# A change to a kernel

A Trainium2 kernel in raw Bass. Each change is traced through the code before it is run; then its result is given, and at the end why.

## The inputs

From the reference program:

~~~python
D_MODEL = 1024
BATCH = 1
SEQ = 512
DEPTH = 2
EPS = 1e-6
NEG_INF = -1e30
RET_HEADS = 4
RET_DK = 128
RET_DV = 128
RET_CHUNK = 128
RET_ROPE_BASE = 10000.0
SG_GROUPS = 4
SG_DIM = 128
SG_CHUNK = 128
DIL_PAIRS = ((128, 1), (512, 4), (2048, 16))
DIL_HEADS = 4
DIL_HD = 128
DIL_BLOCK = 128
N_DIL = 3
RET_KW = RET_HEADS * RET_DK
RET_W = RET_HEADS * RET_DV
SG_W = SG_GROUPS * SG_DIM
DIL_W = DIL_HEADS * DIL_HD
BRANCH_W = 512
N_BRANCH = 3
D_FF = ((8 * D_MODEL + 3 * 256 - 1) // (3 * 256)) * 256
IN_SPLITS = (RET_KW, RET_KW, RET_W, RET_W, SG_W, SG_W,
             N_DIL * DIL_W, N_DIL * DIL_W, N_DIL * DIL_W, N_BRANCH * D_MODEL)
N_IN = 10752
kernel_name = "hybrid_retention_gmlp_dilated_attention_trunk"
_drawn_inputs = setup_inputs
def setup_inputs(seed: int = 0) -> dict:
    key = jax.random.key(seed)
    ks = jax.random.split(key, 16)
    f32 = jnp.float32
    nrm = lambda k, shape: jax.random.normal(k, shape, f32)
    x = nrm(ks[0], (BATCH, SEQ, D_MODEL))
    g_mix = 1.0 + 0.02 * nrm(ks[1], (DEPTH, D_MODEL))
    w_in = nrm(ks[2], (DEPTH, D_MODEL, N_IN)) * D_MODEL ** -0.5
    ret_norm_g = 1.0 + 0.02 * nrm(ks[3], (DEPTH, RET_W))
    sg_ln_g = 1.0 + 0.02 * nrm(ks[4], (DEPTH, SG_W))
    sg_ln_b = 0.02 * nrm(ks[5], (DEPTH, SG_W))
    sg_w = nrm(ks[6], (DEPTH, SG_GROUPS, SG_CHUNK, SG_CHUNK)) * SG_CHUNK ** -0.5
    sg_b = 1.0 + 0.02 * nrm(ks[7], (DEPTH, SG_GROUPS, SG_CHUNK))
    dil_q_norm_g = 1.0 + 0.02 * nrm(ks[8], (DEPTH, DIL_HD))
    dil_k_norm_g = 1.0 + 0.02 * nrm(ks[9], (DEPTH, DIL_HD))
    w_branch = nrm(ks[10], (DEPTH, N_BRANCH, BRANCH_W, D_MODEL)) * BRANCH_W ** -0.5
    w_o = nrm(ks[11], (DEPTH, D_MODEL, D_MODEL)) * D_MODEL ** -0.5
    g_ffn = 1.0 + 0.02 * nrm(ks[12], (DEPTH, D_MODEL))
    w_gate_up = nrm(ks[13], (DEPTH, D_MODEL, 2 * D_FF)) * D_MODEL ** -0.5
    w_down = nrm(ks[14], (DEPTH, D_FF, D_MODEL)) * D_FF ** -0.5
    return {"x": x, "g_mix": g_mix, "w_in": w_in, "ret_norm_g": ret_norm_g,
            "sg_ln_g": sg_ln_g, "sg_ln_b": sg_ln_b, "sg_w": sg_w, "sg_b": sg_b,
            "dil_q_norm_g": dil_q_norm_g, "dil_k_norm_g": dil_k_norm_g,
            "w_branch": w_branch, "w_o": w_o, "g_ffn": g_ffn,
            "w_gate_up": w_gate_up, "w_down": w_down}
def setup_inputs(seed=0):
    import zlib
    import numpy as np
    out = dict(_drawn_inputs(seed))
    spreads = {}
    factors = {'ret_norm_g': 6.644,
     'sg_ln_g': 8.0,
     'sg_ln_b': 7.469,
     'sg_b': 5.884,
     'dil_q_norm_g': 8.0,
     'dil_k_norm_g': 8.0,
     'g_ffn': 2.948}
    for name, (base, spread) in spreads.items():
        noise = np.random.default_rng([zlib.crc32(name.encode()), seed]).standard_normal(out[name].shape)
        drawn = base * np.exp(spread * noise) if base else spread * noise
        out[name] = jnp.asarray(drawn.astype(out[name].dtype))
    for name, factor in factors.items():
        out[name] = (out[name] * factor).astype(out[name].dtype)
    return out
~~~

## The kernel

This version passes the check below. Parts that the changes do not touch are left out, as marked.

~~~python
from contextlib import ExitStack
import numpy as np
import concourse.bass as bass
from concourse import mybir
P = 128
D_MODEL = 1024
SEQ = 512
DEPTH = 2
EPS = 1e-6
HEADS = 4
N_GROUP = 3
D_FF = 2816
KT = D_MODEL // P
BLK = SEQ // P
FF_HALF = D_FF // P // 2
DILATIONS = ((128, 1), (512, 4), (2048, 16))
ROPE_BASE = 10000.0
NEG = -1e30
SCALE = float(P) ** -0.5
RAW_SLOTS = 3
PART_SLOTS = 3
ALU = mybir.AluOpType
ACT = mybir.ActivationFunctionType
AX_X = mybir.AxisListType.X
# ... lines 25 to 31 left out
        t += [("v", h, g) for g in range(N_GROUP)]
    for h in range(HEADS):
        t += [("rq", h), ("rk", h), ("rv", h), ("rg", h)]
    def gated(branch):
        out = []
        for n in range(0, KT, 2):
            out += [("gate", branch, n), ("gate", branch, n + 1), ("proj", branch, n), ("proj", branch, n + 1)]
        return out
    t += gated(2)
    t += [("sv", c) for c in range(HEADS)] + [("su", c) for c in range(HEADS)]
    t += gated(0) + gated(1)
    t += [("wo", n) for n in range(KT)]
    for half in range(2):
        for j in range(FF_HALF):
            t += [("fgate", half, j), ("fup", half, j)]
        t += [("down", half, n) for n in range(KT)]
    return t
TILES = tiles_of_layer()
AT = {t: i for i, t in enumerate(TILES)}
def blocks_of_tiles():
    out, n = [], 0
    for t in TILES:
        k = 4 if t[0] == "proj" else FF_HALF if t[0] == "down" else KT
        out.append([((n + i) // 8, (n + i) % 8, i) for i in range(k)])
        n += k
    assert n % 8 == 0
    return out, n // 8
BLOCKS, SLABS = blocks_of_tiles()
STRIDE = 16 * SLABS
FIRST_USE = {s: min(i for i, b in enumerate(BLOCKS) if any(x[0] == s for x in b)) for s in range(SLABS)}
LAST_BLOCK = {b[0]: (i, b) for i, bs in enumerate(BLOCKS) for b in bs}
PART_SLOT = [s % PART_SLOTS for s in range(SLABS - PART_SLOTS)] + list(range(PART_SLOTS))
SLOT_BEFORE = [next((u for u in range(s - 1, -1, -1) if PART_SLOT[u] == PART_SLOT[s]), SLABS - PART_SLOTS + s)
               for s in range(SLABS)]
SPLIT_AHEAD = 2
SECOND_SLAB_AT = 4
PROJECTION_EVENTS = []
for _i, _bs in enumerate(BLOCKS):
    PROJECTION_EVENTS += [("slab", b[0]) for b in _bs[:-1] if LAST_BLOCK[b[0]] == (_i, b)] + [(_i,)]
SCALED_ROLES = {"rq", "rk", "v", "rv", "sv", "rg", "su", "gate", "fgate"}
ACTIVATED_ROLES = {"sv", "rg", "su", "gate", "fgate"}
PHASES = 4
assert DILATIONS[0] == (P, 1) and SEQ == PHASES * P
assert all(d % PHASES == 0 and w >= SEQ for w, d in DILATIONS[1:])
SCORE_BLOCKS = [(0, b, kb) for b in range(BLK) for kb in range(max(b - 1, 0), b + 1)]
SCORE_BLOCKS += [(g, r, r) for g in range(1, N_GROUP) for r in range(PHASES)]
UNIT_OF_GROUP = {0: (0, 1), 1: (2,), 2: (3,)}
UNITS = [[n for n, (g, b, _) in enumerate(SCORE_BLOCKS) if UNIT_OF_GROUP[g][b // 2 if g == 0 else 0] == u]
         for u in range(4)]
def rows_of_unit(u):
    out = []
    for n in UNITS[u]:
        g, b, _ = SCORE_BLOCKS[n]
        if out and out[-1][:2] == (g, b):
            out[-1] = (g, b, out[-1][2], out[-1][3] + 1)
        else:
            out.append((g, b, n, 1))
    return out
def mask_of(g, n):
    return {0: 2 - n, 1: 1, 2: 2}[g]
SPATIAL_MASK = 3
def schedule():
    pre = {i: [] for i in range(len(TILES))}
    post = {i: [] for i in range(len(TILES))}
    for h in range(HEADS):
        t = AT["k", h, 0]
        for j in range(N_GROUP):
            post[t + j] += [("square", "ck", h, j), ("split_sq", "ck", h, j)]
            pre[t + (2, 4, 4)[j]] += [("rowstat", "ck", h, j), ("rowstd", "ck", h, j)]
            post[t + 3 + j] += [("rowinv", "ck", h, j), ("rowscale", "ck", h, j)]
            post[t + 3 + j] += [("square", "cq", h, j)]
            pre[t + 4 + j] += [("stat", "cq", h, j)]
            if j > 0:
                pre[t + 7 + j] += [("vtrans", "v", h, j)]
        pre[t + 6] += [("rstd", "cq", h)]
        pre[t + 7] += [("scores", h, 0), ("scores", h, 1), ("expo", h, 0), ("vtrans", "v", h, 0)]
        pre[t + 8] += [("scores", h, 2), ("scores", h, 3), ("expo", h, 1)]
# ... lines 109 to 117 left out
        if h == 0:
            post[t] += [("weigh", HEADS - 1)]
        post[t + 1] += [("rotate", "rk", h)]
        pre[t + 3] += [("vtrans", "rv", h)] + [("rscore", h, m) for m in range(2)]
        pre[t + 4] += [("rscore", h, m) for m in range(2, BLK)]
        pre[t + 6] += [("rpv", h), ("ocopy", h), ("square", "r", h), ("split_sq", "r", h)]
        pre[t + 7] += [("rowstat", "r", h), ("rowstd", "r", h)]
        post[t + 7] += [("rowinv", "r", h)]
        post[t + 8] += [("rowscale", "r", h), ("high", "yr", h), ("low", "yr", h)]
    t = AT["sv", 0]
    for c in range(HEADS):
        pre[t + c + 1] += [("vtrans", "sv", c)]
    post[t + 4] += [("lnvar",)]
    for b in range(BLK):
        post[t + 5 + b] += [("ln", b)]
    for g in range(HEADS):
        post[AT["gate", 0, 2 + 2 * g] if g < 3 else AT["gate", 1, 0]] += [("mix", g), ("high", "ys", g), ("low", "ys", g)]
    for n in range(KT):
        post[AT["proj", 1, n]] += [("high", "m", n), ("low", "m", n)]
        for tile, which in ((AT["wo", n], 1), (AT["down", 1, n], "next")):
            post[tile] += [("high", "h", which, n), ("low", "h", which, n), ("square", "n", which, n)]
            if n > 0:
                post[tile] += [("sumsq", "n", which, n)]
            if n == KT - 1:
                pre[tile] += [("load_sqrt",)]
    for half in range(2):
        for j in range(FF_HALF):
            post[AT["fup", half, j]] += [("high", "f", half, j), ("low", "f", half, j)]
    post[AT["down", 1, KT - 2]] += [("fill_split",), ("split_high", "next", 0), ("split_low", "next", 0)]
    pre[AT["down", 1, KT - 1]] += [("split_high", "next", 1), ("split_low", "next", 1)]
    pre[AT["down", 1, 0]] = [("fill_ahead",)] + pre[AT["down", 1, 0]]
    steps, split = [], SPLIT_AHEAD
    for i in range(len(TILES)):
        if i in AFTER_NORM:
            w = AFTER_NORM.index(i)
            steps += [("main", i, 0, KT), ("main", i + 1, 0, STAT_AT), ("stat", "n", w), ("rstd", "n", w),
                      ("main", i + 1, STAT_AT, BCAST_AT), ("bcast", "n", w), ("keep_rstd", w),
                      ("main", i + 1, BCAST_AT, KT)]
        elif i - 1 not in AFTER_NORM:
            steps.append(("main", i, 0, len(BLOCKS[i])))
        todo = []
        while split < PART_SLOTS or (split < SLABS and FIRST_USE[split - PART_SLOTS + 1] <= i + 1
                                     and LAST_BLOCK[SLOT_BEFORE[split]][0] <= i):
            todo.append(split)
            split += 1
        for s in todo:
            steps.append(("split_high", s))
            if FIRST_USE[s] <= i:
                steps.append(("split_low", s))
        steps += pre[i] + [("evac", i)] + [("split_low", s) for s in todo if FIRST_USE[s] > i] + post[i]
    assert split == SLABS
    return steps
STAT_AT, BCAST_AT = 3, KT - 1
AFTER_NORM = (AT["k", 0, 0], AT["fgate", 0, 0])
STEPS = schedule()
def keys(kind, *starts):
    return [s[1:] for s in STEPS if s[0] == kind and (not starts or s[1] in starts)]
class Signal:
    def __init__(self, sem, events, ahead=()):
        self.sem = sem
        events = [k for k in events if "next" not in k]
        self.number = {k: i + 1 for i, k in enumerate(list(ahead) + events)}
        self.count = len(events)
        self.ahead = len(ahead)
        assert len(self.number) == len(events) + len(ahead) < STRIDE
    def at(self, base, *key):
        if "next" in key:
            key = key[1:] if key[0] == "next" else tuple(0 if k == "next" else k for k in key)
            return base + STRIDE + self.number[key]
        return base + self.number[key]
T_USERS = []
for _s in STEPS:
    if _s[0] in ("bcast", "rowstat", "vtrans", "ptrans"):
        T_USERS.append(_s)
S_USERS = []
# ... lines 193 to 195 left out
SQ_KEYS = keys("square")
SCALED_TILES = [t for t in TILES if t[0] in SCALED_ROLES]
STAT_GROUPS = keys("rstd")
ROW_KEYS = keys("rowstat")
PROD_KEYS = [s[1:] for s in STEPS if s[0] == "high" and s[1] not in ("yc", "h")]
GATE_TILES = [i for i, t in enumerate(TILES) if t[0] in ("gate", "fgate")]
def build(nc, x_in, weights, gain_first, vecs, spatial, rows, rotation, decay, masks, ident_in, pairs_dram, out):
    with ExitStack() as ctx:
        def sb(name, shape, dt=F32):
            return ctx.enter_context(nc.sbuf_tensor(name, shape, dt))
        def signal(name, events, ahead=()):
            return Signal(ctx.enter_context(nc.semaphore(name)), events, ahead)
# ... lines 208 to 269 left out
        RS_OFF = [m * SEQ - P * m * (m - 1) // 2 for m in range(BLK)]
        psum = [ctx.enter_context(nc.psum_tensor(f"bank{i}", [P, SEQ], F32)) for i in range(8)]
# ... lines 272 to 278 left out
        tile_done = signal("slab_used_tile_done", PROJECTION_EVENTS)
        slab_used = Signal(tile_done.sem, PROJECTION_EVENTS)
        for i, bs in enumerate(BLOCKS):
            for s in {b[0] for b in bs}:
                if LAST_BLOCK[s] == (i, bs[-1]):
                    slab_used.number["slab", s] = tile_done.number[i,]
        tile_stored = signal("tile_stored", keys("evac"))
        activated = signal("activated", [k for k in keys("evac") if TILES[k[0]][0] in ACTIVATED_ROLES])
        squared = signal("squared", keys("square"), [("n", 0, n) for n in range(KT)])
        summed = signal("squares_summed", keys("sumsq"), [("n", 0, n) for n in range(1, KT)])
        stat_done = signal("stat_done", keys("stat"))
        rstd_kept = signal("norm_rstd_kept", keys("keep_rstd"))
        std_ready = signal("std_ready", keys("rstd"))
        sq_high_ready = signal("squares_high_ready", keys("split_sq"))
        sq_split = signal("squares_split", keys("split_sq"))
        rowstat_done = signal("rowstat_done", keys("rowstat"))
        rowstd_ready = signal("rowstd_ready", keys("rowstd"))
        rstd_ready = signal("rstd_ready", keys("rstd"))
        bcast_done = signal("bcast_done", keys("bcast"))
        product = signal("product_ready", PROD_KEYS)
        h_ahead = [("h", 0, n) for n in range(KT)]
# ... lines 300 to 319 left out
        ln_std = signal("ln_std_ready", [()])
        sqrt_loaded = signal("sqrt_loaded", [(i,) for i in range(len(keys("load_sqrt")))])
        ln_done = signal("ln_done", keys("ln"))
        vector_chain = ctx.enter_context(nc.semaphore("vector_chain"))
        ident_loaded = ctx.enter_context(nc.semaphore("ident_loaded"))
        first_gain_loaded = ctx.enter_context(nc.semaphore("first_gain_loaded"))
        tables_loaded = ctx.enter_context(nc.semaphore("tables_loaded"))
        consts_set = ctx.enter_context(nc.semaphore("consts_set"))
        vec_loaded = ctx.enter_context(nc.semaphore("vec_loaded"))
        spatial_loaded = ctx.enter_context(nc.semaphore("spatial_loaded"))
        pairs_written = ctx.enter_context(nc.semaphore("pairs_written"))
        pairs_swapped = ctx.enter_context(nc.semaphore("pairs_swapped"))
        decay_loaded = ctx.enter_context(nc.semaphore("decay_loaded"))
        wait_carried = ctx.enter_context(nc.semaphore("wait_carried"))
        out_stored = ctx.enter_context(nc.semaphore("out_stored"))
        x_loaded = [ctx.enter_context(nc.semaphore(f"x_loaded{n}")) for n in range(KT)]
        def by_phase(dst, src, other, permuted):
            if not permuted:
                return dst, src, other
            return (dst.rearrange("p (r i) -> p i r", r=PHASES), src.rearrange("p (i r) -> p i r", r=PHASES),
                    other.rearrange("p (i r) -> p i r", r=PHASES))
        def in_turn(stored):
            return stored.rearrange("p (a t) -> p t a", a=2)
        def parted(tokens):
            return tokens.rearrange("p (t a) -> p a t", a=2)
        def halves(stored):
            return stored.rearrange("p (a t) -> p a t", a=2)
        def own_wait(eng):
            eng.sem_inc(wait_carried, 1)
        def wait_square_read(eng, base, key):
            n = SQ_KEYS.index(key)
            before = SQ_KEYS[n - 2] if n >= 2 else ("n", 0, KT - 2 + n)
            if before in ROW_KEYS:
                eng.wait_ge(sq_split.sem, sq_split.at(base, *before))
            elif before[0] == "n":
                eng.wait_ge(summed.sem, summed.at(base, "n", before[1], max(before[2], 1)))
            else:
                eng.wait_ge(stat_done.sem, stat_done.at(base, *before))
        def square_parts(key):
            return [part[:, ROW_KEYS.index(key) % 2, :] for part in row_sq]
        def std_place(key):
            if key[0] == "r":
                return ret_std
            return prod[:, key[2], :] if key[2] < 2 else k_std2
        def wait_turn_bank(pe, base, n):
            if n < 2:
                return
            u = T_USERS[n - 2]
            if u[0] == "vtrans":
                pe.wait_ge(v_stored.sem, v_stored.at(base, *u[1:]))
            elif u[0] == "ptrans":
                pe.wait_ge(probsT_stored.sem, probsT_stored.at(base, *u[1:]))
            elif u[0] == "rowstat":
                pe.wait_ge(rowstd_ready.sem, rowstd_ready.at(base, *u[1:]))
            else:
                pe.wait_ge(rstd_kept.sem, rstd_kept.at(base, u[2]))
        def fill_up(eng, sig):
            eng.sem_inc(sig.sem, STRIDE - sig.ahead - sig.count)
        def close(eng, base, sigs):
            for sig in sigs:
                eng.wait_ge(sig.sem, base + sig.ahead + sig.count)
                fill_up(eng, sig)
        def parts(key):
            kind = key[0]
            if kind == "h":
                return h_high[:, key[2], :], h_low[:, key[2], :]
            n = {"yc": 0, "ys": 0, "yr": 4, "m": 4, "f": 0}[kind] + key[-1]
            return in_high[:, n, :], in_low[:, n, :]
        def input_tile(i, k):
            t = TILES[i]
            key = {"proj": lambda: ({2: "yc", 0: "yr", 1: "ys"}[t[1]], k),
                   "wo": lambda: ("m", k), "down": lambda: ("f", t[1], k)}.get(
                t[0], lambda: ("h", 1 if t[0] in ("fgate", "fup") else 0, k))()
            return key, parts(key)
        def sum_squares(eng, base, w, n):
            eng.wait_ge(squared.sem, squared.at(base, "n", w, n))
            if n > 1:
                eng.wait_ge(summed.sem, summed.at(base, "n", w, n - 1))
            eng.tensor_tensor(ssq, sq[:, 0, :] if n == 1 else ssq, sq[:, n % 2, :], ALU.add).then_inc(summed.sem, 1)
        block = ctx.enter_context(nc.Block())
        @block.gpsimd
        def _(pool):
            for n in range(1, KT):
                sum_squares(pool, 0, 0, n)
        @block.sync
        def _(sp):
            def load(base, s, row_of):
                slot = s % RAW_SLOTS
                sp.dma_start(raw[:, slot, :, :].rearrange("p a n -> p (a n)"),
                             weights[bass.ds(row_of, 1)].rearrange("a p n -> (a p) n")).then_inc(
                    raw_loaded[slot].sem, 16)
            def load_vecs(layer):
                sp.dma_start(vec[:, :], vecs[bass.ds(layer, 1)].rearrange("a p n -> (a p) n")).then_inc(
                    vec_loaded, 16)
            def load_spatial(layer):
                sp.dma_start(sgw[:, :, :], spatial[bass.ds(layer, 1)].rearrange("a p g n -> (a p) g n")).then_inc(
                    spatial_loaded, 16)
                sp.dma_start(row[:, :, :].rearrange("p r n -> p (r n)"),
                             rows[bass.ds(layer, 1)].rearrange("a r n -> (a r n)").partition_broadcast(P)).then_inc(
                    spatial_loaded, 16)
            def load_decay(base, h):
                if h > 0:
                    sp.wait_ge(score_taken.sem, score_taken.at(base, "rscore", h - 1, BLK - 1))
                sp.dma_start(decay_sb[:, :], decay[h]).then_inc(decay_loaded, 16)
            def behind(tile):
                return max(b[0] for b in BLOCKS[AT[tile]]) + RAW_SLOTS
            order = {s: n for n, s in enumerate(STEPS)}
            def load_behind(*step):
                return next(s for s in range(RAW_SLOTS + SPLIT_AHEAD, SLABS)
                            if order["split_low", s - RAW_SLOTS] > order[step])
            swap_at = {load_behind("swap", h): h for h in range(HEADS)}
            def write_pairs(base, h):
                sp.wait_ge(pairs_ready.sem, pairs_ready.at(base, h))
                sp.dma_start(pairs_dram[h, 0].rearrange("(b p) q -> p b q", p=P), own[:, 0, :, :]).then_inc(
                    pairs_written, 16)
                sp.dma_start(pairs_dram[h, 1].rearrange("(p r) q -> p r q", r=PHASES), own[:, 1, :, :]).then_inc(
                    pairs_written, 16)
            def read_pairs(base, h):
                sp.wait_ge(pairs_written, base + 32 * (h + 1))
                sp.dma_start(other[:, 1, :, :], pairs_dram[h, 0].rearrange("(p r) q -> p r q", r=PHASES)).then_inc(
                    pairs_swapped, 16)
                sp.dma_start(other[:, 0, :, :], pairs_dram[h, 1].rearrange("(b p) q -> p b q", p=P)).then_inc(
                    pairs_swapped, 16)
# ... lines 443 to 446 left out
            for n in range(KT):
                sp.dma_start(xT[:, n, :], x_in[:, n, :]).then_inc(x_loaded[n], 16)
                if n == SECOND_SLAB_AT:
                    load(0, 1, 1)
            sp.dma_start(ident[:, :], ident_in).then_inc(ident_loaded, 16)
# ... lines 452 to 456 left out
            for layer in range(DEPTH):
                base = layer * STRIDE
                sp.wait_ge(low_ready.sem, low_ready.at(base, "h", 0, KT - 1))
                load_vecs(layer)
                for s in range(RAW_SLOTS, SLABS + RAW_SLOTS):
# ... lines 462 to 464 left out
                    if s - 1 in swap_at:
                        read_pairs(base, swap_at[s - 1])
                    before = s - RAW_SLOTS if s < SLABS else max(u for u in range(SLABS) if u % RAW_SLOTS == slot)
                    sp.wait_ge(part_low_w.sem, part_low_w.at(base, before))
                    if s >= SLABS:
                        fill_up(sp, raw_loaded[slot])
                    load(base, slot if s >= SLABS else s, layer * SLABS + s)
                    if s in decay_at:
                        load_decay(base, decay_at[s])
                    if s == behind(("proj", 1, 0)):
                        sp.wait_ge(score_taken.sem, score_taken.at(base, "mix", HEADS - 1))
                        sp.wait_ge(spatial_loaded, base + 32)
                        sp.sem_inc(spatial_loaded, STRIDE - 32)
                        load_spatial(layer + 1)
                for sem, count in ((vec_loaded, 16), (pairs_written, 32 * HEADS), (pairs_swapped, 32 * HEADS)):
                    sp.wait_ge(sem, base + count)
                    sp.sem_inc(sem, STRIDE - count)
                sp.wait_ge(decay_loaded, base + 16 * HEADS)
                sp.sem_inc(decay_loaded, STRIDE - 16 * HEADS)
            for n in range(KT):
                sp.wait_ge(tile_stored.sem, tile_stored.at((DEPTH - 1) * STRIDE, AT["down", 1, n]))
                sp.dma_start(out[:, n, :], xT[:, n, :]).then_inc(out_stored, 16)
            for s in range(RAW_SLOTS):
                sp.wait_ge(raw_loaded[s].sem, DEPTH * STRIDE + 16)
            sp.wait_ge(spatial_loaded, DEPTH * STRIDE + 32)
            sp.wait_ge(out_stored, 16 * KT)
        @block.tensor
        def _(pe):
            pe.wait_ge(consts_set, 4)
            def matmul(o, w, m, start, stop):
                return pe.matmul(o, w, m, start=start, stop=stop)
            seen_inputs = set()
            def main(base, i, first, end):
                if i >= 2 and first == 0:
                    pe.wait_ge(tile_stored.sem, tile_stored.at(base, i - 2))
                o, blocks = main_bank[i % 2], BLOCKS[i]
                for n in range(first, end):
                    s, place, k = blocks[n]
                    if FIRST_USE[s] == i and (n == 0 or blocks[n - 1][0] != s):
                        pe.wait_ge(part_low_w.sem, part_low_w.at(base, s))
                    key, (hi, lo) = input_tile(i, k)
                    if key not in seen_inputs:
                        seen_inputs.add(key)
                        pe.wait_ge(low_ready.sem, low_ready.at(base, *key))
                    wh, wl = w_high[:, PART_SLOT[s], place, :], w_low[:, PART_SLOT[s], place, :]
                    matmul(o[:, :], wh, in_turn(hi), n == 0, False)
                    matmul(o[:, :], wh, in_turn(lo), False, False)
                    last = matmul(o[:, :], wl, in_turn(hi), False, n == len(blocks) - 1)
                    if n == len(blocks) - 1:
                        last.then_inc(tile_done.sem, 1)
                    elif LAST_BLOCK[s] == (i, (s, place, k)):
                        last.then_inc(slab_used.sem, 1)
            def stat(base, key):
                group = key[:2]
                if (key[0] == "n" or key[2] == 0) and STAT_GROUPS.index(group) > 0:
                    pe.wait_ge(std_ready.sem, std_ready.at(base, *STAT_GROUPS[STAT_GROUPS.index(group) - 1]))
                if key[0] == "n":
                    pe.wait_ge(summed.sem, summed.at(base, *key, KT - 1))
                    squares, col = ssq, 0
                else:
                    pe.wait_ge(squared.sem, squared.at(base, *key))
                    squares, col = sq[:, SQ_KEYS.index(key) % 2, :], BLK * key[2]
                for b in range(BLK):
                    last = matmul(stat_bank[:, col + b:col + b + 1], squares[:, b * P:(b + 1) * P], ones[:, 0:1],
                                  True, True)
                last.then_inc(stat_done.sem, 1)
            def turn(base, user):
                n = T_USERS.index(user)
                wait_turn_bank(pe, base, n)
                return turn_bank[n % 2]
            def score_target(base, user):
                n = S_USERS.index(user)
                if n >= 2:
                    pe.wait_ge(score_taken.sem, score_taken.at(base, *S_USERS[n - 2]))
                return score_bank[n % 2]
            for base in range(0, DEPTH * STRIDE, STRIDE):
                seen_inputs.clear()
                for kind, *key in STEPS:
                    key = tuple(key)
                    if kind == "main":
                        main(base, *key)
                    elif kind == "stat":
                        stat(base, key)
                    elif kind == "bcast":
                        o = turn(base, (kind,) + key)
                        if key == ("n", 0):
# ... lines 551 to 562 left out
                    elif kind == "vtrans":
                        o = turn(base, (kind,) + key)
                        ready = activated if key[0] == "sv" else tile_stored
                        pe.wait_ge(ready.sem, ready.at(base, AT[key]))
                        slot = SCALED_TILES.index(key) % 2
# ... lines 568 to 571 left out
                    elif kind == "scores":
                        h, u = key
                        o = score_target(base, (kind,) + key)
                        for g in sorted({r[0] for r in rows_of_unit(u)}):
                            pe.wait_ge(k_scaled.sem, k_scaled.at(base, "ck", h, g))
                        for g, b, first, n in rows_of_unit(u):
                            at, k0 = (first - UNITS[u][0]) * P, SCORE_BLOCKS[first][2]
                            last = matmul(o[:, at:at + n * P], qk[g][:, b * P:(b + 1) * P],
                                          qk[3 + g][:, k0 * P:(k0 + n) * P], True, True)
# ... lines 581 to 588 left out
                    elif kind == "pv":
                        h, g = key
                        if g == 0 and h > 0:
                            pe.wait_ge(low_ready.sem, low_ready.at(base, "yc", h - 1))
                        pe.wait_ge(v_stored.sem, v_stored.at(base, "v", h, g))
                        pe.wait_ge(probsT_stored.sem, probsT_stored.at(base, h, UNIT_OF_GROUP[g][-1]))
                        for n, (of, b, kb) in enumerate(SCORE_BLOCKS):
                            if of == g:
                                o = (out_bank[:, b * P:(b + 1) * P] if g == 0 else
                                     out_bank[:, :].rearrange("p (i r) -> p r i", r=PHASES)[:, b, :])
                                last = matmul(o, v_tok[g][:, kb, :], probsT[:, n, :],
                                              n == 0, n == len(SCORE_BLOCKS) - 1)
                        last.then_inc(pv_done.sem, 1)
                    elif kind == "fill_ahead":
# ... lines 603 to 619 left out
                                          m == 0, m == BLK - 1)
                        last.then_inc(ret_done.sem, 1)
                    elif kind == "mix":
                        g, = key
                        o = score_target(base, ("mix", g))
                        pe.wait_ge(ln_done.sem, ln_done.at(base, BLK - 1))
                        for b in range(BLK):
                            last = matmul(o[:, b * P:(b + 1) * P], sg_v[:, b, g * P:(g + 1) * P], sgw[:, g, :],
                                          True, True)
                        last.then_inc(scored.sem, 1)
                close(pe, base, [tile_done])
        @block.scalar
        def _(act):
            act.wait_ge(consts_set, 4)
            def split(base, *key):
                s = key[-1]
                raw_base = base + STRIDE if "next" in key else base
                act.wait_ge(raw_loaded[s % RAW_SLOTS].sem, raw_base + 16 * (s // RAW_SLOTS + 1))
                if "next" in key or s >= SPLIT_AHEAD:
                    if "next" in key or s >= PART_SLOTS:
                        act.wait_ge(slab_used.sem, slab_used.at(base, "slab", SLOT_BEFORE[s]))
                act.activation(w_high[:, PART_SLOT[s], :, :], raw[:, s % RAW_SLOTS, :, :], ACT.Copy).then_inc(
                    part_high_w.sem, 1)
            def high_of_x(dst, n, gain):
                act.activation(halves(dst), parted(xT[:, n, :]), ACT.Copy, scale=gain[:, n:n + 1]).then_inc(
                    high_ready.sem, 1)
            act.activation(sqrt_out[:, :], eps[:, :], ACT.Sqrt)
            act.wait_ge(first_gain_loaded, 16)
            split(0, 0)
            for n in range(KT):
                act.wait_ge(x_loaded[n], 16)
                high_of_x(h_high[:, n, :], n, first_gain)
                if n >= 2:
                    act.wait_ge(summed.sem, summed.at(0, "n", 0, max(n - 2, 1)))
                act.activation(sq[:, n % 2, :], xT[:, n, :], ACT.Square).then_inc(squared.sem, 1)
                if n == SECOND_SLAB_AT + 1:
                    split(0, 1)
            for base in range(0, DEPTH * STRIDE, STRIDE):
                for kind, *key in STEPS:
                    key = tuple(key)
                    if kind == "split_high":
                        split(base, *key)
                    elif kind == "fill_ahead":
                        close(act, base, [squared, sq_high_ready, rowstd_ready, high_ready, activated, std_ready, v_stored, exp_ready,
                                          shift_exp_ready, probsT_stored, ret_copied, ln_std])
                    elif kind == "fill_split":
                        close(act, base, [part_high_w])
                    elif kind == "load_sqrt":
                        act.activation(sqrt_out[:, :], eps[:, :], ACT.Sqrt).then_inc(sqrt_loaded.sem, 1)
                    elif kind == "evac":
                        i, = key
                        t = TILES[i]
                        if t[0] not in ACTIVATED_ROLES:
                            continue
                        act.wait_ge(tile_stored.sem, tile_stored.at(base, i))
                        src = scaled[:, SCALED_TILES.index(t) % 2, :]
                        if t[0] == "sv":
                            dst, func = src, ACT.Gelu_apprx_tanh
                        elif t[0] == "rg":
                            if t[1] > 1:
                                act.wait_ge(product.sem, product.at(base, "yr", t[1] - 2))
                            dst, func = ret_g[t[1] % 2], ACT.Silu
                        elif t[0] == "su":
                            dst, func = sg_u[t[1]], ACT.Gelu_apprx_tanh
                        else:
                            n = GATE_TILES.index(i)
                            dst, func = gates[n % 2], ACT.Sigmoid if t[0] == "gate" else ACT.Silu
                            if n >= 2:
                                u = TILES[GATE_TILES[n - 2]]
                                j = AT["proj" if u[0] == "gate" else "fup", u[1], u[2]]
                                act.wait_ge(tile_stored.sem, tile_stored.at(base, j))
                        act.activation(dst, src, func).then_inc(activated.sem, 1)
                    elif kind == "square":
# ... lines 693 to 698 left out
                        else:
                            src = qk[key[2] + (3 if key[0] == "ck" else 0)]
                            act.wait_ge(tile_stored.sem, tile_stored.at(base, AT[key[0][1], key[1], key[2]]))
                        act.activation(sq[:, SQ_KEYS.index(key) % 2, :], src, ACT.Square).then_inc(squared.sem, 1)
                    elif kind == "split_sq":
# ... lines 704 to 708 left out
                    elif kind == "rowstd":
# ... lines 710 to 715 left out
                        act.activation(std_place(key), turn_bank[T_USERS.index(("rowstat",) + key) % 2][:, :], ACT.Sqrt,
                                       bias=eps[:, 0:1], scale=1.0 / P).then_inc(rowstd_ready.sem, 1)
                    elif kind == "rstd":
                        n = STAT_GROUPS.index(key)
                        if n > 0:
                            act.wait_ge(rstd_ready.sem, rstd_ready.at(base, *STAT_GROUPS[n - 1]))
                        act.wait_ge(stat_done.sem, stat_done.at(base, *([k for k in keys("stat") if k[:2] == key][-1])))
                        cols = N_GROUP * BLK if key[0] == "cq" else BLK
                        width = D_MODEL if key[0] == "n" else P
# ... lines 725 to 727 left out
                    elif kind == "high":
                        if key[0] == "h":
                            tile = AT["wo", key[2]] if key[1] == 1 else AT["down", 1, key[2]]
                            act.wait_ge(tile_stored.sem, tile_stored.at(base, tile))
                            high_of_x(parts(key)[0], key[2], vec[:, 0:KT] if key[1] == 1 else vec[:, KT:2 * KT])
                            continue
# ... lines 734 to 750 left out
                    elif kind == "expo":
                        h, step = key
                        act.wait_ge(max_ready.sem, max_ready.at(base, h, step))
                        for u in ((0, 1), (2, 3))[step]:
                            for g, b, first, n in rows_of_unit(u):
                                p = probs[:, first:first + n, :]
                                e = act.activation(p, p, ACT.Exp, bias=own[:, step, b, 0:1], scale=crow[:, g, b:b + 1],
                                                   accum_out=own[:, 0, b, 1:2] if g == 0 else den[:, g - 1, b:b + 1])
# ... lines 759 to 762 left out
                    elif kind == "ptrans":
                        h, u = key
                        act.wait_ge(probs_turned.sem, probs_turned.at(base, h, u))
                        n = len(UNITS[u])
                        src = turn_bank[T_USERS.index((kind,) + key) % 2][:, 0:n * P].rearrange("p (n k) -> p n k", k=P)
                        act.activation(probsT[:, UNITS[u][0]:UNITS[u][0] + n, :], src, ACT.Copy).then_inc(
                            probsT_stored.sem, 1)
                    elif kind == "ocopy":
                        h, = key
                        act.wait_ge(ret_done.sem, ret_done.at(base, h))
                        if h > 0:
                            act.wait_ge(product.sem, product.at(base, "yr", h - 1))
                        act.activation(ret_y[:, :], out_bank[:, :], ACT.Copy).then_inc(ret_copied.sem, 1)
                    elif kind == "lnvar":
                        act.wait_ge(ln_var.sem, ln_var.at(base))
                        act.activation(lnstd[:, :], mv[:, :, 1], ACT.Sqrt, bias=eps[:, 0:1]).then_inc(ln_std.sem, 1)
                close(act, base, [sqrt_loaded])
        @block.vector
        def _(dve):
            dve.memset(ones[:, :], 1.0).then_inc(consts_set, 1)
            dve.wait_ge(consts_set, 1)
            dve.tensor_copy(ones_r[:, :], ones[:, :]).then_inc(consts_set, 1)
            dve.memset(eps[:, :], EPS).then_inc(consts_set, 1)
            dve.memset(eps_q[:, :], EPS * P).then_inc(consts_set, 1)
            def split(base, *key):
                s = key[-1]
                dve.wait_ge(part_high_w.sem, part_high_w.at(base, *key))
                dve.tensor_tensor(w_low[:, PART_SLOT[s], :, :], raw[:, s % RAW_SLOTS, :, :],
                                  w_high[:, PART_SLOT[s], :, :], ALU.subtract).then_inc(part_low_w.sem, 1)
            def low_of_x(dst, high, n, gain):
                dve.scalar_tensor_tensor(halves(dst), parted(xT[:, n, :]), gain[:, n:n + 1], halves(high), ALU.mult,
                                         ALU.subtract).then_inc(low_ready.sem, 1)
            split(0, 0)
            dve.wait_ge(first_gain_loaded, 16)
            for n in range(KT):
                dve.wait_ge(high_ready.sem, high_ready.at(0, "h", 0, n))
                low_of_x(h_low[:, n, :], h_high[:, n, :], n, first_gain)
                if n == SECOND_SLAB_AT + 1:
                    split(0, 1)
            for base in range(0, DEPTH * STRIDE, STRIDE):
                chained = [0]
                def chain(ins):
                    ins.then_inc(vector_chain, 1)
                    chained[0] += 1
                    dve.wait_ge(vector_chain, base + chained[0])
                def product_slot(key):
                    n = PROD_KEYS.index(key)
                    if n >= 2:
                        dve.wait_ge(low_ready.sem, low_ready.at(base, *PROD_KEYS[n - 2]))
                    return prod[:, n % 2, :]
                tmp_read = []
                def tmp_free():
                    if tmp_read:
                        sig, key = tmp_read[-1]
                        dve.wait_ge(sig.sem, sig.at(base, *key))
                for kind, *key in STEPS:
                    key = tuple(key)
                    if kind == "split_low":
                        split(base, *key)
                    elif kind == "fill_split":
                        close(dve, base, [part_low_w])
                    elif kind == "fill_ahead":
                        close(dve, base, [summed, sq_split, low_ready, rstd_kept, rstd_ready, product, rotated, k_scaled,
                                          score_taken, max_ready, pairs_ready, shift_ready, probs_ready, ln_var,
                                          ln_done])
                        dve.wait_ge(vector_chain, base + chained[0])
                        dve.sem_inc(vector_chain, STRIDE - chained[0])
                        chained_before = chained[0]
                    elif kind == "sumsq":
                        sum_squares(dve, base, *key[1:])
                    elif kind == "keep_rstd":
                        w, = key
                        dve.wait_ge(bcast_done.sem, bcast_done.at(base, "n", w))
                        dve.tensor_copy(norm_rstd[:, :], turn_bank[T_USERS.index(("bcast", "n", w)) % 2][:, :]).then_inc(
                            rstd_kept.sem, 1)
                        dve.wait_ge(rstd_kept.sem, rstd_kept.at(base, w))
# ... lines 839 to 841 left out
                    elif kind == "evac":
                        i, = key
                        t = TILES[i]
                        dve.wait_ge(tile_done.sem, tile_done.at(base, i))
                        src = main_bank[i % 2][:, :]
                        if t[0] in SCALED_ROLES:
                            n = SCALED_TILES.index(t)
                            if n >= 2:
# ... lines 850 to 854 left out
                                else:
                                    dve.wait_ge(activated.sem, activated.at(base, AT[u]))
                            operands = by_phase(scaled[:, n % 2, :], src, norm_rstd[:, :], t[0] == "v" and t[2] > 0)
                            dve.tensor_tensor(*operands, ALU.mult).then_inc(tile_stored.sem, 1)
                        elif t[0] in ("q", "k"):
                            operands = by_phase(qk[t[2] + (3 if t[0] == "k" else 0)], src, norm_rstd[:, :], t[2] > 0)
                            dve.tensor_tensor(*operands, ALU.mult).then_inc(tile_stored.sem, 1)
                        elif t[0] == "proj":
                            _, br, n = t
                            dve.wait_ge(activated.sem, activated.at(base, AT["gate", br, n]))
                            g = gates[GATE_TILES.index(AT["gate", br, n]) % 2]
                            if br == 2:
                                dve.tensor_tensor(merged[n], src, g, ALU.mult).then_inc(tile_stored.sem, 1)
                            else:
                                tmp_free()
                                chain(dve.tensor_tensor(tmp[:, :], src, g, ALU.mult))
                                tmp_read.append((tile_stored, (i,)))
                                if br == 0:
                                    dve.tensor_tensor(merged[n], merged[n], tmp[:, :], ALU.add).then_inc(tile_stored.sem, 1)
                                else:
                                    dst = product_slot(("m", n))
                                    chain(dve.tensor_tensor(dst, merged[n], tmp[:, :], ALU.add))
                                    dve.sem_inc(product.sem, 1)
                                    dve.sem_inc(tile_stored.sem, 1)
                        elif t[0] in ("wo", "down"):
                            dve.tensor_tensor(xT[:, t[-1], :], src, xT[:, t[-1], :], ALU.add).then_inc(tile_stored.sem, 1)
                        else:
                            g = AT["fgate", t[1], t[2]]
                            dve.wait_ge(activated.sem, activated.at(base, g))
                            dst = product_slot(("f", t[1], t[2]))
                            tmp_free()
                            tmp_read.append((tile_stored, (i,)))
                            chain(dve.tensor_tensor(tmp[:, :], src, norm_rstd[:, :], ALU.mult))
                            chain(dve.tensor_tensor(dst, tmp[:, :], gates[GATE_TILES.index(g) % 2], ALU.mult))
                            dve.sem_inc(product.sem, 1)
                            dve.sem_inc(tile_stored.sem, 1)
                    elif kind == "rotate":
                        dst, half = ret_q if key[0] == "rq" else ret_k, P // 2
                        src = scaled[:, SCALED_TILES.index(key) % 2, :]
                        dve.wait_ge(tile_stored.sem, tile_stored.at(base, AT[key]))
                        tmp_free()
                        dve.tensor_tensor(dst, src, rot[:, 0, :], ALU.mult)
# ... lines 897 to 900 left out
                    elif kind == "low":
# ... lines 902 to 907 left out
                        dve.tensor_tensor(halves(lo), parted(src), halves(hi), ALU.subtract).then_inc(low_ready.sem, 1)
                    elif kind == "rstd":
                        dve.wait_ge(std_ready.sem, std_ready.at(base, *key))
                        if key[0] == "cq":
# ... lines 912 to 924 left out
                    elif kind == "rowinv":
                        dve.wait_ge(rowstd_ready.sem, rowstd_ready.at(base, *key))
                        chain(dve.reciprocal(std_place(key), std_place(key)))
                    elif kind == "rowscale" and key[0] == "ck":
                        k = qk[3 + key[2]]
                        dve.scalar_tensor_tensor(k, k, gqk[:, 0:1], std_place(key), ALU.mult, ALU.mult).then_inc(
# ... lines 931 to 940 left out
                    elif kind == "scores":
# ... lines 942 to 946 left out
                        src = score_bank[S_USERS.index((kind,) + key) % 2]
                        for g, b, first, n in rows_of_unit(u):
                            at, m = (first - UNITS[u][0]) * P, mask_of(g, n)
                            last = dve.tensor_tensor_reduce(
                                probs[:, first:first + n, :].rearrange("p n k -> p (n k)"), src[:, at:at + n * P],
                                mask[:, m:m + n, :].rearrange("p a n -> p (a n)"), 1.0, -3e38,
                                ALU.add, ALU.max, smax[:, g, b:b + 1])
# ... lines 954 to 969 left out
                    elif kind == "weigh":
# ... lines 971 to 980 left out
                        chain(dve.tensor_tensor(factor[:, :, :], inverse[:, :, :], shift_exp[:, 0, :, :], ALU.mult))
                        first = probs[:, 0, :]
                        dve.tensor_scalar(first, first, factor[:, 0, 0:1], None, ALU.mult)
                        p = probs[:, 1:7, :].rearrange("p (b k) n -> p b (k n)", k=2)
                        dve.tensor_tensor(p, p, factor[:, 0, 1:BLK].unsqueeze(2).broadcast_to([P, BLK - 1, 2 * P]), ALU.mult)
# ... lines 986 to 1035 left out
                assert chained[0] == chained_before
                close(dve, base, [tile_stored])
def _columns():
    ka, va, ga, ub, vb = 512, 1024, 1536, 2048, 2560
    qc = 3072
    kc, vc, gates = qc + 1536, qc + 3072, qc + 4608
    def of(t):
        if t[0] in "qkv":
            return {"q": qc, "k": kc, "v": vc}[t[0]] + t[2] * 512 + t[1] * P
        if t[0] == "gate":
            return gates + t[1] * D_MODEL + t[2] * P
        return {"rq": 0, "rk": ka, "rv": va, "rg": ga, "su": ub, "sv": vb}[t[0]] + t[1] * P
    return of
def _weights(w_in, w_branch, w_o, w_gate_up, w_down):
    of = _columns()
    out = np.empty((DEPTH * SLABS + RAW_SLOTS, P, 8, P), np.float32)
    for layer in range(DEPTH):
        for t, blocks in zip(TILES, BLOCKS):
            if t[0] == "proj":
                src, col, row0 = w_branch[layer, t[1]], t[2] * P, 0
# ... lines 1056 to 1084 left out
def kernel(x, g_mix, w_in, ret_norm_g, sg_ln_g, sg_ln_b, sg_w, sg_b, dil_q_norm_g, dil_k_norm_g, w_branch, w_o,
# ... lines 1086 to 1088 left out
    def per_layer(a, n):
        return np.asarray(a).reshape(DEPTH, n, P).transpose(0, 2, 1)
    def and_again(a):
        return np.ascontiguousarray(np.concatenate([a, a[-1:]]))
# ... lines 1093 to 1106 left out
    aps = [nc.dram_tensor(name, a.shape, mybir.dt.from_np(a.dtype), kind="ExternalInput").ap()
           for name, a in arrays.items()]
    out = nc.dram_tensor("out_t", (P, KT, SEQ), F32, kind="ExternalOutput").ap()
    pairs = nc.dram_tensor("pairs_by_token", (HEADS, 2, SEQ, 2), F32, kind="Internal").ap()
# ... lines 1111 to 1115 left out
~~~

## The check

Each version is built for the chip and then run in the instruction-level simulator with its race detector on. The run must end, and the outputs must be finite and agree with the reference within bounds. A version can fail by a data race, a semaphore race, a deadlock, NaN or inf, wrong values, a read of memory that it has not written, or a refusal by the build. The simulator fills memory that was never written with NaN and refuses most reads of bytes that still belong to an earlier tile.

## Change 1, to the kernel above

~~~diff
--- before.py
+++ after.py
@@ -64,7 +64,7 @@
 SLOT_BEFORE = [next((u for u in range(s - 1, -1, -1) if PART_SLOT[u] == PART_SLOT[s]), SLABS - PART_SLOTS + s)
                for s in range(SLABS)]
 SPLIT_AHEAD = 2
-SECOND_SLAB_AT = 4
+SECOND_SLAB_AT = 0
 PROJECTION_EVENTS = []
 for _i, _bs in enumerate(BLOCKS):
     PROJECTION_EVENTS += [("slab", b[0]) for b in _bs[:-1] if LAST_BLOCK[b[0]] == (_i, b)] + [(_i,)]
@@ -150,9 +150,13 @@
     for i in range(len(TILES)):
         if i in AFTER_NORM:
             w = AFTER_NORM.index(i)
-            steps += [("main", i, 0, KT), ("main", i + 1, 0, STAT_AT), ("stat", "n", w), ("rstd", "n", w),
-                      ("main", i + 1, STAT_AT, BCAST_AT), ("bcast", "n", w), ("keep_rstd", w),
-                      ("main", i + 1, BCAST_AT, KT)]
+            if w == 0:
+                steps += [("main", j, k, k + 1) for k in range(KT) for j in (i, i + 1)]
+                steps += [("stat", "n", w), ("rstd", "n", w), ("bcast", "n", w), ("keep_rstd", w)]
+            else:
+                steps += [("main", i, 0, KT), ("main", i + 1, 0, STAT_AT), ("stat", "n", w), ("rstd", "n", w),
+                          ("main", i + 1, STAT_AT, BCAST_AT), ("bcast", "n", w), ("keep_rstd", w),
+                          ("main", i + 1, BCAST_AT, KT)]
         elif i - 1 not in AFTER_NORM:
             steps.append(("main", i, 0, len(BLOCKS[i])))
         todo = []
@@ -497,6 +501,8 @@
             def main(base, i, first, end):
                 if i >= 2 and first == 0:
                     pe.wait_ge(tile_stored.sem, tile_stored.at(base, i - 2))
+                elif base > 0 and first == 0:
+                    pe.wait_ge(tile_stored.sem, tile_stored.at(base - STRIDE, len(TILES) - 2 + i))
                 o, blocks = main_bank[i % 2], BLOCKS[i]
                 for n in range(first, end):
                     s, place, k = blocks[n]
@@ -652,7 +658,7 @@
                 if n >= 2:
                     act.wait_ge(summed.sem, summed.at(0, "n", 0, max(n - 2, 1)))
                 act.activation(sq[:, n % 2, :], xT[:, n, :], ACT.Square).then_inc(squared.sem, 1)
-                if n == SECOND_SLAB_AT + 1:
+                if n == SECOND_SLAB_AT:
                     split(0, 1)
             for base in range(0, DEPTH * STRIDE, STRIDE):
                 for kind, *key in STEPS:
@@ -797,7 +803,7 @@
             for n in range(KT):
                 dve.wait_ge(high_ready.sem, high_ready.at(0, "h", 0, n))
                 low_of_x(h_low[:, n, :], h_high[:, n, :], n, first_gain)
-                if n == SECOND_SLAB_AT + 1:
+                if n == SECOND_SLAB_AT:
                     split(0, 1)
             for base in range(0, DEPTH * STRIDE, STRIDE):
                 chained = [0]
~~~

### Trace

1. The diff, hunk by hunk.
   - `SECOND_SLAB_AT` goes from 4 to 0. It places the load of slab 1 (raw slot 1) in the SP prologue.
   - `schedule()`: for `w == 0`, the mains of tiles i and i+1 become sixteen one-block steps, alternating. `stat`, `rstd`, `bcast` and `keep_rstd` follow all sixteen. The `w == 1` branch is as before.
   - `main`: a new wait on `tile_stored` when `base > 0`, `first == 0` and i < 2. It concerns `main_bank[0]` and `main_bank[1]`.
   - ACT and DVE prologues: `split(0, 1)` moves from loop trip 5 to trip 0 (`w_high`, `w_low`, `part_high_w`, `part_low_w`).

2. Prologue on SP. `load(0, 1, 1)` now follows the DMA of x tile 0 and increments `raw_loaded[1]` by 16. Raw slot 1 has no earlier user. The load of slab 0 and of the first gain lies in left-out lines that the diff does not touch. `x_loaded[n]` is one semaphore per tile, so moving a DMA among them confuses no count.

3. Prologue on ACT and DVE. Can the earlier split form a cycle?
   - ACT trip 0 waits `x_loaded[0]`, writes `h_high` 0 and squares 0. Its `split(0, 1)` then waits `raw_loaded[1]` >= 16, which depends on SP alone. s = 1 is below `SPLIT_AHEAD`, so there is no `slab_used` wait.
   - DVE trip 0 waits `high_ready` for h 0, writes `h_low` 0, then waits `part_high_w` for slab 1.
   - ACT raises that count before trip 1, needing nothing from DVE. Pool's sum for n = 1 needs squares 0 and 1, which come after the split and do not wait on DVE. ACT's trip 2 waits the sum for n = 1, which is Pool's.
   - Slab order stays 0, 1 on both semaphores, and h order stays 0 to 7 on `high_ready` and `low_ready`. No cycle.

4. The new main steps, layer 0. The printed offsets (`post[t + 3 + j]` squares cq, `pre[t+4+j]` stats cq) fit k tiles at t, q tiles at t+3; the very head of `tiles_of_layer` is left out. `AT["k", 0, 0]` = 0 is what the passing schedule needs; its i+1 main is issued at the pair and `elif i - 1 not in AFTER_NORM` skips it afterwards.
   - Trip k = 0: tile 0 block 0 is slab 0 place 0. `FIRST_USE[0] == 0 and n == 0` waits `part_low_w` at 1, and input ("h", 0, 0) waits `low_ready`. Three matmuls go to bank 0, the first with start.
   - Tile 1 block 0 is slab 1, so it waits `part_low_w` at 2, which step 3 supplies. Its input key is already in `seen_inputs`; the same PE queue waited for it one step earlier, so the data is there.
   - Trip k = 3: tile 0 waits `low_ready` for h 3; tile 1 reuses it; neither starts a slab.
   - Trip k = 7: tile 0's last matmul has stop and increments `tile_done` to 1, then tile 1's makes it 2. `PROJECTION_EVENTS` gives (0,) then (1,), the same order, since each tile fills one whole slab.

5. Do two open accumulation groups disturb each other? The Trainium skill's PSUM page says a starting matmul clears written bits only over its own 2 KiB bank and the quadrants it writes. Each psum tensor is [P, 512] float32, one bank; tiles 0 and 1 choose `main_bank[i % 2]`. The list is defined in left-out lines, but evacuation of one bank while the other is being filled already requires distinct banks. Start occurs only at n == 0 of each tile, so neither group clears the other's bits.

6. Layer 1: can tile 1's first matmul overwrite the last `down` tile?
   - Tiles per layer: 36 + 16 + 48 + 8 + 8 + 60 = 176. The last two `down` tiles are 174 (bank 0) and 175 (bank 1).
   - Formerly tile 1 began after all of tile 0, whose k = 7 waits `low_ready` for ("h", next, 7), itself behind the evacuation of 175. Now tile 1 begins after only block 0 of tile 0.
   - Its slab wait does not help: `split_low next 1` sits in `pre[AT["down", 1, KT - 1]]`, before `evac(175)`. Without more, this would be a race in bank 1.
   - The new line waits `tile_stored.at(base - STRIDE, len(TILES) - 2 + i)`. With base = STRIDE and i = 1 that is the number of (175,), 176; with i = 0, 175. These are raised by the additions into `xT` that read banks 1 and 0. The parity matches because 176 is even. Closed for both banks.

7. Is that wait sound as a semaphore wait? DVE's `close(dve, base, [tile_stored])` waits for base + 176 and then adds STRIDE - 176, so the value only rises; 176 is reached solely by the last evacuation. No clear intervenes, and the layer-1 events start above STRIDE. For layer 0 the `elif` is false, so no negative value arises. For the other single-block steps `first` is nonzero, so the wait happens once per tile.

8. Does the new wait deadlock? PE has already issued mains 174 and 175 and passed `close(pe, ..., [tile_done])`. Evacuation 175 needs `tile_done`, and before it DVE's `split_low next 1`, fed by ACT after `slab_used` for slab SLABS - 2, which PE raises while doing tile 175. Nothing there needs layer-1 PE work.

9. The moved statistics. `stat n 0` waits `summed` for n = 7 and writes `stat_bank`; `rstd`, `bcast`, `keep_rstd` keep their relative order, so `T_USERS`, `STAT_GROUPS` and every `Signal` number are unchanged. `evac(0)` still follows `keep_rstd` on DVE, so `norm_rstd` is written before use. The PE mains of tiles 0 and 1 need no statistic, so finishing them first blocks nobody.
   - `ssq` is read later than before. The next `sumsq` to write it is that of w = 1, after the `wo` tiles; PE's in-order queue and the evacuations' `tile_done` waits lie between.
   - The `sq` slots of the "n" squares are protected by `summed`, not by the time of `stat`. Part of the `bcast` and `rstd` text is left out, and unchanged.

10. Slab recycling. `LAST_BLOCK[0]` and `LAST_BLOCK[1]` are still tiles 0 and 1. The splits that reuse their slots wait `slab_used`, mapped onto `tile_done` 1 and 2. The `w == 0` interleave finishes slab 0 later, yet the increment still sits on its last reading matmul, and main 2 has to wait only for `evac(0)`. `load_behind` uses `order` over `STEPS`; the new tuples are unique and leave the split order alone.

11. Weighing. The riskiest new access is tile 1's block 0 in layer 1, starting in bank 1 while the previous layer's tile 175 may be unread; `len(TILES) - 2 + i` in the new `tile_stored` wait closes it. The earlier slab-1 split has a load, a high part and a low part in consistent order. No fault was found, so the forecast is a pass, with slight doubt from the left-out lines.

Verdict before the run: it passes the check (chance of passing: 91 in 100).

### Result

The version passed the check. It also gave the right result on a Trainium2 chip.

## Why change 1 passed

A near version failed with a data race:

~~~text
PsumBankConflict: PSUM bank conflict (core 0): PE WRITE(bank1) and the earlier DVE READ(bank1) both use PSUM bank 1, partitions 0-31, and nothing orders them: the earlier instruction is DVE instruction #763 and engine PE is only synchronized with DVE instructions through #762.
Prior Instruction I-15323 : DVE TensorTensor wait:S[slab_used_tile_done]>=196 out=[dt.float32@xT_set+3584:[[4096, 128], [1, 512]]] in=[dt.float32@bank1_set:[[512, 128], [1, 512]], dt.float32@xT_set+3584:[[4096, 128], [1, 512]]] op=AluOpType.add  update:S[tile_stored]++1
[cut]
~~~

From that version to this one:

~~~diff
--- before.py
+++ after.py
@@ -502,4 +502,6 @@
                 if i >= 2 and first == 0:
                     pe.wait_ge(tile_stored.sem, tile_stored.at(base, i - 2))
+                elif base > 0 and first == 0:
+                    pe.wait_ge(tile_stored.sem, tile_stored.at(base - STRIDE, len(TILES) - 2 + i))
                 o, blocks = main_bank[i % 2], BLOCKS[i]
                 for n in range(first, end):
~~~

The easiest place to break is bank 1 at the layer boundary. The steps `("main", j, k, k + 1) for k in range(KT) for j in (i, i + 1)` start tile 1 right after block 0 of tile 0. Earlier, tile 0's block 7 had already waited on `low_ready` for the last h tile, which follows the read of tile 175.

The remaining wait is too weak: `("split_low", "next", 1)` stands in `pre[AT["down", 1, KT - 1]]`, before `evac(175)`. The line that holds is `pe.wait_ge(tile_stored.sem, tile_stored.at(base - STRIDE, len(TILES) - 2 + i))`: for i = 1 it waits for 176, raised by the addition that reads bank 1.

The near version lacks exactly that `elif`. Its message names a PE write of bank1 against I-15323, an add reading bank1 into `xT` at offset 3584 = 7 × 512, so n = 7; its wait for 196, the last of the layer's 176 tile and 20 slab events, makes it the last `down` tile, 175. DVE #763 is one past #762, which is likely that split.

The deciding rule stands in the message (nothing orders the two) and on the PSUM page, which forbids two engines on one bank and quadrant at once.

The trace in hindsight. The forecast was right, and by the real cause: step 6 found the lost order on bank 1 and the line restoring it; the near run confirms that without the line it is a race.

Step 3, "squares 0 and 1, which come after the split": square 0 comes before `split(0, 1)` in ACT's trip 0, and only square 1 follows it; the absence of a cycle stands. Step 9, "after the `wo` tiles": the first such `sumsq` stands in the `post` of `wo` tile 1, before six of the eight; the wait on that tile's `tile_done` still covers `ssq`. Step 10, "main 2 has to wait only for `evac(0)`": it also waits `part_low_w` for slab 2.

The message settles that tile 175 uses bank 1, which step 6 stated from the parity of its index; tile order in step 4 and the `bcast` and `rstd` text in step 9 rest on left-out lines. The 176 tiles recount correctly.

To carry over. When matmuls of two accumulation groups are interleaved so that the second bank starts earlier, check whether its previous reader was ordered only through a wait late in the first group, and require a wait that implies that reader's completion.
